# A change to a kernel

A Trainium2 kernel in raw Bass. Each change is traced through the code before it is run; then its result is given, and at the end why.

## The inputs

From the reference program:

~~~python
D_MODEL = 1024
BATCH = 1
SEQ = 512
DEPTH = 2
N_A_LAYERS = DEPTH // 2
N_B_LAYERS = DEPTH - N_A_LAYERS
D_SSM = D_MODEL
SSM_GROUP = 16
N_GROUPS = D_SSM // SSM_GROUP
STATE = 64
N_HEADS = 16
HEAD_DIM = 64
D_ATT = N_HEADS * HEAD_DIM
D_FF = 2816
CONV_W = 3
Q_BLOCK = 128
EPS = 1e-6
DT_MIN = 1e-3
DT_MAX = 1e-1
CTX_LEN = 256
GRID_W = 64
ROPE_BASE = 10000.0
GQA_HEADS = 8
GQA_KV_HEADS = 2
GQA_HEAD_DIM = 64
MLA_HEADS = 8
MLA_Q_RANK = 256
MLA_KV_RANK = 128
MLA_NOPE_DIM = 64
MLA_ROPE_DIM = 32
MLA_V_DIM = 64
ATTN_WIDTH = GQA_HEADS * GQA_HEAD_DIM + MLA_HEADS * MLA_V_DIM
ATTN_SPLITS = (GQA_HEADS * GQA_HEAD_DIM, GQA_KV_HEADS * GQA_HEAD_DIM, GQA_KV_HEADS * GQA_HEAD_DIM,
               MLA_Q_RANK, MLA_KV_RANK, MLA_ROPE_DIM, ATTN_WIDTH)
ATTN_IN = (GQA_HEADS + 2 * GQA_KV_HEADS) * GQA_HEAD_DIM + MLA_Q_RANK + MLA_KV_RANK + MLA_ROPE_DIM + ATTN_WIDTH
HY_WIDTH = D_MODEL
HY_ORDER = 2
HY_SHORT = 3
HY_BANDS = 16
HY_EMB = 1 + 2 * HY_BANDS
HY_FFN = 64
def setup_inputs(seed=0):
    out = dict(first_inputs(seed))
    for name, value in second_inputs(seed + 1).items():
        if name != "x":
            out[name + "_2"] = value
    return out
def setup_inputs(seed=0):
    import zlib
    import numpy as np
    out = dict(_drawn_inputs(seed))
    spreads = {}
    factors = {'norm_mix': 5.403,
     'norm_ffn': 2.794,
     'norm_kv': 5.363,
     'norm_final': 2.871,
     'ssm_a_re': 8.0,
     'ssm_b_re': 3.208,
     'ssm_b_im': 3.172,
     'ssm_c_re': 3.218,
     'ssm_c_im': 3.164,
     'ffn_conv_b': 8.0,
     'ctx_2': 3.129,
     'ada_b_2': 4.483,
     'norm_w_2': 4.952,
     'attn_q_norm_2': 8.0,
     'attn_k_norm_2': 8.0,
     'mla_q_norm_2': 8.0,
     'mla_kv_norm_2': 8.0,
     'hy_conv_b_2': 21.495,
     'hy_ffn_b1_2': 4.393,
     'hy_ffn_b2_2': 3.472,
     'hy_freq_2': 8.0}
    for name, (base, spread) in spreads.items():
        noise = np.random.default_rng([zlib.crc32(name.encode()), seed]).standard_normal(out[name].shape)
        drawn = base * np.exp(spread * noise) if base else spread * noise
        out[name] = __import__('jax').numpy.asarray(drawn.astype(out[name].dtype))
    for name, factor in factors.items():
        out[name] = (out[name] * factor).astype(out[name].dtype)
    return out
~~~

## The kernel

This version passes the check below. Parts that the changes do not touch are left out, as marked.

~~~python
from contextlib import ExitStack
import numpy as np
import concourse.bass as bass
from concourse import mybir
ALU = mybir.AluOpType
# ... lines 6 to 11 stand in the diff
L = 512
LC = 256
LA = LC + L
F = 2816
FT = F // P
# ... lines 17 to 19 left out
NC_ = L // CH
HEADS = 16
HD = 64
# ... lines 23 to 28 stand in the diff
PI_MID = float(np.float32(TWO_PI - 6.28125))
PI_LO = float(np.float32(TWO_PI - 6.28125 - np.float64(np.float32(TWO_PI - 6.28125))))
ROUND = 12582912.0
PI_SAFE = 3.1415925
COLS = {}
# ... lines 34 to 42 left out
def build(nc, A, out, dbg=None):
    ctx = ExitStack()
    with ctx:
        def sb(name, w):
            return ctx.enter_context(nc.sbuf_tensor(name, [P, w], F32))
# ... lines 48 to 56 stand in the diff
        rms = sb("rms", L)
        scr = sb("scr", 4 * L)
# ... lines 59 to 65 stand in the diff
            return mats[:, MATS[n] * P:(MATS[n] + 1) * P]
        def col(n, i=0, r=P):
            return cols[0:r, COLS[n] + i:COLS[n] + i + 1]
# ... lines 69 to 77 stand in the diff
            "spec_in0", "spec_in1", "spec_used", "os_ready", "yw_dve", "yw_pool", "cs_ready", "zs_ready", "z_ready", "gate2",
            "out_done", "ctx_in", "dft_in", "phase", "kpe_ready", "qkv_ready", "arg_ready", "dbg")}
        freed, filled, last_release, tile = [0] * 8, [0] * 8, [None] * 8, {}
        turn = [0]
        def take(pe, key, bank=None, n=1, release=None):
            if bank is None:
                bank = turn[0] % 8
                turn[0] += 1
            for r in {last_release[b] for b in range(bank, bank + n)} - {None}:
                pe.wait_ge(*r)
            filled[bank] += 1
            if release is None:
                freed[bank] += 1
                release = (bank_free[bank], freed[bank])
            for b in range(bank, bank + n):
                last_release[b] = release
            assert key not in tile, key
            tile[key] = (bank, filled[bank], release)
            return psum[:, bank:bank + n, :] if n > 1 else psum[:, bank, :]
        def ps(key, n=1):
            b = tile[key][0]
            return psum[:, b:b + n, :] if n > 1 else psum[:, b, :]
        def full(key):
            return bank_full[tile[key][0]], tile[key][1]
        def free(key):
            return tile[key][2]
        def fills(ins, key):
# ... lines 105 to 122 stand in the diff
        P1, P2, XS, CAO = 0, 8192, 16384, 20544
        BA = bigv(P1, 8192).rearrange("p (r g m) -> p r g m", r=2, g=GH)
# ... lines 125 to 135 left out
        PW = sq[:, 1024:1600].rearrange("p (r j g) -> p r j g", r=2, j=9)
        RTMP = sq[:, 1600:1728].rearrange("p (a r g) -> p a r g", a=2, r=2)
        A8 = sq[:, 1728:1856].rearrange("p (a r g) -> p a r g", a=2, r=2)
        CC = scr[:, 0:1024].rearrange("p (r g h) -> p r g h", r=2, g=GH)
        CT = scr[:, 1024:2048].rearrange("p (r g h) -> p r g h", r=2, g=GH)
# ... lines 141 to 151 stand in the diff
        O = bigv(16384, 4096).rearrange("p (k t) -> p k t", k=KT)
        ZW = 1280
# ... lines 154 to 159 left out
        QM = bigv(0, 4096).rearrange("p (h t) -> p h t", h=8)
# ... lines 161 to 172 left out
        KPE = Hb[:, 0:LA]
# ... lines 174 to 187 left out
        OCS = sq[:, 0:1024].rearrange("p (a n) -> p a n", a=2)
# ... lines 189 to 217 left out
        def _(pe):
            n_sq = [0]
            nh = [0]
            def norm(name):
                src, n, m, _ = norm_src(name)
                o = take(pe, ("norm", name))
                for k in range(len(src)):
                    pe.wait_ge(S["sq_ready"], n_sq[0] + 1)
                    n_sq[0] += 1
                    i = pe.matmul(o[:, 0:n], mat(m), sq[:, (k % 4) * L:(k % 4) * L + n], start=k == 0,
                                  stop=k == len(src) - 1)
                    if k < len(src) - 1:
                        i.then_inc(S["sq_used"], 1)
                fills(i, ("norm", name))
            def x_release(base, m):
                return None if base is None else (S["x_ready"], base + m + 1)
            def lin(name, w, nb, src, kts=KT, wait=None, n=L, ms=2, x_base=None):
                for p_ in range(nb):
                    s, wp = panel(pe, w[p_][:, :], kts)
                    for m in range(ms):
                        key = (name, ms * p_ + m)
                        o = take(pe, key, release=x_release(x_base, ms * p_ + m))
                        for k in range(kts):
                            if wait and p_ == 0 and m == 0:
                                wait(k)
                            i = pe.matmul(o[:, 0:n], wp[:, k, m * P:(m + 1) * P], src(k), start=k == 0,
                                          stop=k == kts - 1)
                        fills(i, key)
                    panel_done(s, full(key))
            def h_wait(k):
                pe.wait_ge(S["h_ready"], nh[0] + k + 1)
            pe.wait_ge(S["consts_in"], 32)
            norm("mix0")
            for nb in range(4):
                s, wp = panel(pe, A["ssm_w_in"][nb][:, :], KT)
                for jt in range(2):
                    key = ("u", nb, jt)
                    o = take(pe, key)
                    for jj in range(2):
                        for k in range(KT):
                            if nb == 0 and jt == 0 and jj == 0:
                                h_wait(k)
# ... lines 260 to 265 left out
            for t in range(16):
                key = ("bt", t)
                o = take(pe, key)
                if t == 0:
                    pe.wait_ge(S["ba_ready"], 1)
# ... lines 271 to 274 left out
            for t in range(8):
                key = ("U", t)
                if t == 0:
                    for nb in range(4):
                        for jt in range(2):
                            pe.wait_ge(*free(("u", nb, jt)))
# ... lines 281 to 303 left out
            for t in range(16):
                key = ("K", t)
                o = take(pe, key)
                if t == 0:
                    pe.wait_ge(S["ca_ready"], 1)
# ... lines 309 to 316 left out
            pe.wait_ge(S["t_in"], 128)
            for t in range(8):
                key = ("Y", t)
                o = take(pe, key)
                if t == 0:
                    pe.wait_ge(S["x_states"], 1)
                for g_ in range(4):
                    gi = 4 * t + g_
                    for gh in range(2):
                        h0, g = gh * 64, gh * GH + gi
                        dst = o[h0:h0 + 64, g_ * P:(g_ + 1) * P]
# ... lines 328 to 333 left out
            for m in range(8):
# ... lines 335 to 337 left out
                if m == 0:
                    for t in range(8):
                        pe.wait_ge(*free(("Y", t)))
                for jo in range(CH):
                    i = pe.transpose(o[:, jo * 64:jo * 64 + 64], YTM[h0:h0 + 64, jo, ci * P:(ci + 1) * P],
                                     mat("ident")[h0:h0 + 64, h0:h0 + 64])
                fills(i, key)
# ... lines 345 to 383 stand in the diff
                for tp in range(2):
                    key = ("v", nb, tp)
                    o = take(pe, key)
# ... lines 387 to 395 left out
            lin("q", A["attn_w_q"], 4, lambda k: H[:, k, :], wait=h_wait)
# ... lines 397 to 399 left out
            def scores(h):
                key = ("z", h)
                o = take(pe, key, bank=3 * (h % 2), n=3)
                if h == 0:
                    pe.wait_ge(S["masks_ready"], 2)
# ... lines 405 to 422 left out
            def values(h):
                if h == 0:
                    for nb in range(4):
                        for tp in range(2):
                            pe.wait_ge(*free(("v", nb, tp)))
# ... lines 428 to 448 left out
            lin("wo", A["attn_w_o"], 4, lambda k: O[:, k, :], wait=o_wait, x_base=16)
# ... lines 450 to 452 left out
            pe.wait_ge(S["h_ready"], nh[0] + 16)
            nh[0] += 16
            norm("nw0")
            pe.wait_ge(S["h_ready"], nh[0] + 8)
# ... lines 457 to 459 left out
            s, wp = panel(pe, A["in_kv"][0][:, :], KT)
# ... lines 461 to 477 left out
            s, wp = panel(pe, A["in_ckv"][0][:, :], KT, width=160)
# ... lines 479 to 495 left out
            s, wp = panel(pe, A["mla_w_uq"][0][:, :], 2, width=768)
# ... lines 497 to 503 left out
            s, wp = panel(pe, A["mla_w_ukv"][0][:, :], 1, width=1024)
# ... lines 505 to 515 left out
            for h in range(9):
                key = ("rotm", h)
                o = take(pe, key)
                if h < 8:
                    pe.wait_ge(*free(("qm", h)))
                    src = QM[64:96, h, :]
                else:
                    pe.wait_ge(*free(("kpe", 1)))
                    src = KPE[64:96, LC:LA]
# ... lines 525 to 577 left out
            lin("wo2", A["attn_w_out"], 4, lambda k: G2[:, k, :], wait=o2_wait, x_base=32)
# ... lines 579 to 585 left out
            pe.wait_ge(S["hid_one"], 1)
# ... lines 587 to 614 left out
            for w in ("z0", "z1", "z2", "zg"):
                lin(w, A["hy_in"][4 * ("z0", "z1", "z2", "zg").index(w):], 4, lambda k: H[:, k, :],
                    wait=h_wait if w == "z0" else None)
# ... lines 618 to 669 left out
            lin("wo3", A["hy_w_out"], 4, lambda k: Z0[:, k, :], wait=z_wait, x_base=40)
            norm("final2")
        @block.sync
        def _(sp):
            def put(dst, src, s):
                sp.dma_start(dst, src).then_inc(S[s], 16)
            put(X[:, :, :], A["x"][:, :, :], "x_in")
            put(mats[:, :], A["mats"][:, :], "consts_in")
            put(cols[:, :], A["cols"][:, :], "consts_in")
# ... lines 679 to 688 stand in the diff
        @block.scalar
        def _(act):
# ... lines 691 to 697 left out
            def norm(name, ready=None):
                src, n, _, d = norm_src(name)
                for k, s in enumerate(src):
                    if ready:
                        ready(k)
                    if k >= 4:
                        act.wait_ge(S["sq_used"], n_used[0] + k - 3)
                    act.activation(sq[:, (k % 4) * L:(k % 4) * L + n], s, ACT.Square).then_inc(S["sq_ready"], 1)
                n_used[0] += len(src) - 1
                act.wait_ge(*full(("norm", name)))
                frees(act.activation(rms[:, 0:n], ps(("norm", name))[:, 0:n], ACT.Sqrt, bias=eps, scale=1.0 / d),
                      ("norm", name))
# ... lines 710 to 720 left out
            act.activation(SM[:, 3, :], SM[:, 2, :], ACT.Exp).then_inc(S["ssm_par_act"], 1)
            act.wait_ge(S["arg_ready"], 1)
            act.activation(SM[:, 6, :], SM[:, 4, :], ACT.Exp).then_inc(S["ssm_par_act"], 1)
            act.activation(SM[:, 7:9, :], SM[:, 9:11, :], ACT.Sin).then_inc(S["ssm_par_act"], 1)
# ... lines 725 to 746 left out
            act.wait_ge(S["t_zero"], 1)
            act.wait_ge(S["k_diag"], 2)
            for j in range(CH):
                act.dma_start(T[16 * j:16 * j + 16, :, 16 * j:P], KA[0:16, :, 0:P - 16 * j]).then_inc(S["t_in"], 16)
            act.wait_ge(S["t_in"], 128)
            for t in range(8):
                key = ("Y", t)
                act.wait_ge(*full(key))
                frees(act.activation(YTM[:, :, 64 * t:64 * t + 64].rearrange("p j (g h) -> p g j h", g=4),
                                     ps(key).rearrange("p (g j h) -> p g j h", g=4, j=CH), ACT.Gelu_apprx_tanh), key)
            for m in range(8):
# ... lines 758 to 774 stand in the diff
                        act.wait_ge(S["silu_ready"], FT * l + m - 1)
                    act.wait_ge(*full((f"up{l}", 2 * m)))
# ... lines 777 to 785 stand in the diff
            for t in range(8):
                key = ("k", t)
                act.wait_ge(*full(key))
                step(act.activation(KZ[0:64, 2 * t, :], ps(key)[0:64, :], ACT.Copy))
# ... lines 790 to 816 left out
            n_x[0] += 8
            ffn(1)
# ... lines 819 to 827 stand in the diff
            evac(("ka", 0), KA2[:, 0:LC], src=ps(("ka", 0))[:, 0:LC])
            evac(("ka", 1), KA2[:, LC:LA])
            for t2 in range(2):
                evac(("va", t2), VA[:, 3 * t2:3 * t2 + 3, :].rearrange("p s n -> p (s n)"), src=ps(("va", t2))[:, 0:384])
# ... lines 832 to 858 left out
            def sm_evac(n):
# ... lines 860 to 862 left out
                evac(("pt", n), PT[:, :, qt * P:(qt + 1) * P].rearrange("p (a s) n -> p a s n", a=2),
                     src=ps(("pt", n), 2)[:, :, 0:384].rearrange("p a (s n) -> p a s n", s=3))
# ... lines 865 to 879 left out
            norm("nw1", ready=x_wait)
# ... lines 881 to 896 left out
            def z_odd(o_, hf):
                for f in range(2):
                    u = 4 * o_ + 2 * hf + f
                    if u:
                        act.wait_ge(S["cs_ready"], 2 * u)
                        act.wait_ge(*free(("sp", u - 1, 0)))
                        act.wait_ge(*free(("sp", u - 1, 2)))
                    for a, i in ((1, 0), (3, 1)):
                        evac(("sp", u, a), OCS[:, i, :])
            def z_skip(o_, hf):
                for c in range(4):
# ... lines 908 to 911 left out
                    act.activation(rms[:, 0:L] if k % 2 else sq[:, 1024:1536], Z0[:, k, :], ACT.Copy,
                                   scale=col("skip", 8 * o_ + k)).then_inc(S["zs_ready"], 1)
# ... lines 914 to 925 left out
            norm("final2", ready=x_wait)
        @block.gpsimd
        def _(pool):
            steps = [0]
            def step(i):
                i.then_inc(S["pool_step"], 1)
                steps[0] += 1
            def own():
                pool.wait_ge(S["pool_step"], steps[0])
            pool.wait_ge(S["ssm_in"], 48)
            pool.wait_ge(S["pw_ready"], 1)
# ... lines 937 to 951 left out
            pool.dma_start(scr[0:16, 0:64], A["ssm_d"][:, :]).then_inc(S["d_in"], 16)
            pool.sem_inc(S["ca_ready"], 1)
            pool.wait_ge(*full(("bt", 15)))
            pool.memset(bigv(P1, 8192), 0.0).then_inc(S["t_zero"], 1)
            pool.wait_ge(S["d_in"], 16)
            dg = CT[0:16, :, :, :].rearrange("p r g h -> p (r g) h")
            pool.tensor_tensor(dg, mat("ident")[0:16, 0:16].rearrange("p (a h) -> p a h", a=1).broadcast_to([16, G, GS]),
                               scr[0:16, 0:64].rearrange("p (g a) -> p g a", a=1).broadcast_to([16, G, GS]), ALU.mult) \
                .then_inc(S["k_diag"], 1)
            for t in range(16):
# ... lines 962 to 978 stand in the diff
            pool.dma_start(XC[:, :, :], A["ctx"][:, :, :]).then_inc(S["ctx_in"], 16)
            pool.dma_start(ROPE[:, :, :], A["rope"][:, :, :]).then_inc(S["rope_in"], 16)
# ... lines 981 to 991 left out
            pool.dma_start(small[0:64, 0:128], A["hy_w12"][:, :]).then_inc(S["hid_in"], 16)
            pool.dma_start(EMB[0:33, :], A["emb"][:, :]).then_inc(S["hid_in"], 16)
            pool.dma_start(W3[0:65, :], A["hy_w3"][:, :]).then_inc(S["hid_in"], 16)
            pool.dma_start(DFT[:, :], A["dft"][:, :]).then_inc(S["dft_in"], 16)
            pool.dma_start(DEC[:, :, :], A["decay"][:, :, :]).then_inc(S["dec_in"], 16)
            pool.memset(HID[64:65, 1, :], 1.0).then_inc(S["hid_one"], 1)
# ... lines 998 to 1016 left out
            for u in range(8):
# ... lines 1018 to 1028 left out
                pool.wait_ge(*free(("sp", u, 0)))
                pool.wait_ge(*free(("sp", u, 2)))
# ... lines 1031 to 1043 left out
        def _(dve):
# ... lines 1045 to 1050 left out
            TT, TS, STT = dve.tensor_tensor, dve.tensor_scalar, dve.scalar_tensor_tensor
            def inv_rms(name):
                _, n, _, _ = norm_src(name)
                dve.wait_ge(*free(("norm", name)))
                step(dve.reciprocal(rms[:, 0:n], rms[:, 0:n]))
                own()
                return rms[:, 0:n]
            def norm(name, gain, dst, shift=None, sig="h_ready"):
                src, n, _, _ = norm_src(name)
                r = inv_rms(name)
                for k, s in enumerate(src):
                    if shift is None:
                        STT(dst(k), s if not name == "mix0" else s_perm(s), gain(k), r if not name == "mix0" else s_perm(r),
                            ALU.mult, ALU.mult).then_inc(S[sig], 1)
                    else:
                        step(STT(dst(k), s, gain(k), r, ALU.mult, ALU.mult))
                if shift is not None:
                    own()
                    for k in range(len(src)):
                        TS(dst(k), dst(k), shift(k), None, ALU.add).then_inc(S[sig], 1)
# ... lines 1071 to 1077 left out
            dve.tensor_copy(masks[:, 0, :], mat("ident")).then_inc(S["masks_ready"], 1)
            dve.tensor_copy(masks[:, 1, :], mat("later")).then_inc(S["masks_ready"], 1)
            src, n, _, _ = norm_src("mix0")
            r = inv_rms("mix0")
            for k in range(KT):
# ... lines 1083 to 1089 left out
                i.then_inc(S["h_ready"], 1)
# ... lines 1091 to 1093 left out
            dve.wait_ge(S["ssm_par_act"], 1)
# ... lines 1095 to 1118 left out
            dve.wait_ge(S["ssm_par_act"], 3)
# ... lines 1120 to 1128 left out
            for w in (1, 2, 4):
                lo = slice(1, 1 + w)
                hi = slice(1 + w, 1 + 2 * w)
# ... lines 1132 to 1139 left out
            dve.sem_inc(S["pw_ready"], 1)
# ... lines 1141 to 1179 left out
            dve.sem_inc(S["ba_ready"], 1)
# ... lines 1181 to 1193 left out
            dve.sem_inc(S["x_states"], 1)
# ... lines 1195 to 1197 left out
            for m in range(8):
# ... lines 1199 to 1204 left out
                TT(X[:, m, :], X[:, m, :], t, ALU.add).then_inc(S["x_ready"], 1)
            def add_x(name, gatecol=None):
                for m in range(8):
                    key = (name, m)
                    dve.wait_ge(*full(key))
# ... lines 1210 to 1246 stand in the diff
                    bv = cols[:, COLS[f"adab{l}"]:COLS[f"adab{l}"] + 24].rearrange("p (m a) -> p m a", a=1) \
                        .broadcast_to([P, 24, n])
                    nv = cols[:, COLS[f"nw{l}"]:COLS[f"nw{l}"] + 8].rearrange("p (m a) -> p m a", a=1) \
                        .broadcast_to([P, 8, n])
                    step(TT(av[:, :, 0:n], av[:, :, 0:n], bv, ALU.add))
                    own()
                    step(TS(av[:, 8:16, 0:n], av[:, 8:16, 0:n], 1.0, None, ALU.add))
# ... lines 1254 to 1266 stand in the diff
                    dve.wait_ge(S["conv_base"], FT * l + m + 1)
                    dve.wait_ge(*full(key))
                    step(STT(g[:, 1:L], z[:, 0:L - 1], col(f"conv{l}", FT + m), g[:, 1:L], ALU.mult, ALU.add))
                    own()
# ... lines 1271 to 1284 stand in the diff
                for tp in range(2):
                    key = ("v", nb, tp)
                    dve.wait_ge(*full(key))
                    frees(dve.tensor_copy(VT[:, 2 * tp:2 * tp + 2, nb * 256:nb * 256 + 256],
                                          ps(key).rearrange("p (s n) -> p s n", s=2)), key)
            norm("mix1", lambda k: col("mix1", k), lambda k: H[:, k, :])
            for h in range(HEADS + 2):
                if h < HEADS:
# ... lines 1293 to 1296 left out
                    STT(SP[h % 2], z, 0.0, LN_[h % 2], ALU.max, ALU.add).then_inc(S["sp_raw"], 1)
                if h >= 3 and h % 2 == 1:
                    key = ("o", (h - 3) // 2)
                    dve.wait_ge(*full(key))
                    frees(dve.tensor_copy(O[:, (h - 3) // 2, :], ps(key)), key)
# ... lines 1302 to 1308 stand in the diff
                    "cl": [CKV[:, LC:LA]]}
            gains = {"q": "qn", "kc": "kn", "kl": "kn", "cq": "mq", "cc": "mkv", "cl": "mkv"}
# ... lines 1311 to 1348 left out
            def sm_max(n):
# ... lines 1350 to 1355 left out
                TS(small[:, 576 + n % 4:577 + n % 4], mx, -sm_scale(n), None, ALU.mult).then_inc(S["neg_max"], 1)
            def sm_norm(n):
# ... lines 1358 to 1364 left out
                TS(PR[n % 3], PR[n % 3], r_, None, ALU.mult).then_inc(S["p_ready"], 1)
# ... lines 1366 to 1380 left out
            for i_ in range(2):
                dve.wait_ge(*full(("hid", i_)))
# ... lines 1383 to 1386 left out
                dve.wait_ge(*free(("hid", i_)))
# ... lines 1388 to 1396 left out
                TS(a, a, PI_SAFE, -PI_SAFE, ALU.min, ALU.max).then_inc(S["arg_ready"], 1)
            dve.wait_ge(S["dec_in"], 16)
            for u in range(4):
# ... lines 1400 to 1416 left out
                for t in range(4):
                    TT(FE[:, 0, t, :], FR[:, 0, t, 0:512], FR[:, 1, t, 0:512], ALU.add).then_inc(S["evod"], 1)
                    TT(FE[:, 1, t, :], FR[:, 0, t, 0:512], FR[:, 1, t, 0:512], ALU.subtract).then_inc(S["evod"], 1)
# ... lines 1420 to 1464 left out
            def z_product(o_, hf):
                for f in range(2):
# ... lines 1467 to 1475 left out
                    oc, os_ = OCS[:, 0, :], OCS[:, 1, :]
# ... lines 1477 to 1479 left out
                    TT(CS[:, 1, 0:512], ps(ks[2]), os_, ALU.add).then_inc(cs_, 1)
# ... lines 1481 to 1495 left out
                    TT(YW[:, f, 1, :], PD[:, 0:512], PD[:, 512:1024], ALU.subtract).then_inc(S["yw_dve"], 1)
# ... lines 1497 to 1519 left out
def _panels(w, width=256):
    r, c = w.shape
    return w.reshape(r // P, P, c // width, width).transpose(2, 1, 0, 3).reshape(c // width, P, r // P * width)
# ... lines 1523 to 1579 left out
def layouts(i):
# ... lines 1581 to 1584 left out
    def ssm(v):
        v = v.reshape(2, GH, ST, -1)
        return v.transpose(0, 2, 1, 3).reshape(P, GH, -1)
    dt = np.repeat(g("ssm_log_dt")[0][:, None], ST, axis=1)
    a["ssm_a"] = np.stack([ssm(g("ssm_a_re")[0])[:, :, 0], ssm(g("ssm_a_im")[0])[:, :, 0], ssm(dt)[:, :, 0]], axis=1)
    a["ssm_b"] = np.stack([ssm(g("ssm_b_re")[0]), ssm(g("ssm_b_im")[0])], axis=1)
# ... lines 1591 to 1604 stand in the diff
    a["attn_w_o"] = _panels(g("attn_w_o")[0])
    win = g("attn_w_in_2")[0]
    heads = np.arange(512).reshape(2, 4, 64).transpose(1, 0, 2).reshape(-1)
    a["in_q"] = _panels(win[:, heads])
# ... lines 1609 to 1653 left out
~~~

## The check

Each version is built for the chip and then run in the instruction-level simulator with its race detector on. The run must end, and the outputs must be finite and agree with the reference within bounds. A version can fail by a data race, a semaphore race, a deadlock, NaN or inf, wrong values, a read of memory that it has not written, or a refusal by the build. The simulator fills memory that was never written with NaN and refuses most reads of bytes that still belong to an earlier tile. The race detector takes semaphore waits and drains, with what follows from them, as order. Queue order serves between TensorE's matmuls and transposes, except in the row-tile case below; on another engine it does not order a compute instruction's write after an earlier compute instruction's read, whatever the distance. It also counts as data races, when nothing orders them, two engines on one PSUM bank and 32-partition quadrant, reads included; two matmuls from different row tiles of one tiling mode into one bank and quadrant; and two Pool instructions in which different Q7 cores both read or both write the same 16 partitions, the cores being counted from each operand's start partition. A wait on an engine's compute instruction covers its earlier compute instructions. Most reads of SBUF or PSUM bytes last written under another tensor's name are refused, padding included.

## Change 1, to the kernel above

~~~diff
--- before.py
+++ after.py
@@ -6,6 +6,7 @@
 ACT = mybir.ActivationFunctionType
 AX = mybir.AxisListType
 F32 = mybir.dt.float32
+F32R = mybir.dt.float32r
 P = 128
 D = 1024
 KT = D // P
@@ -23,6 +24,9 @@
 EPS = 1e-6
 PANEL = 8 * 256
 SLOTS = 4
+HALF = KT * P
+HALVES = 2 * FT + 3 * KT
+BIG = 29760
 FB = L // 2
 TWO_PI = 2.0 * np.pi
 PI_HI = float(np.float32(6.28125))
@@ -48,9 +52,6 @@
         def sem(name):
             return ctx.enter_context(nc.semaphore(name))
         X = sb("X", KT * L)[:, :].rearrange("p (k t) -> p k t", k=KT)
-        Hb = sb("Hb", KT * L)
-        H = Hb[:, :].rearrange("p (k t) -> p k t", k=KT)
-        ring = sb("ring", SLOTS * PANEL)
         mats = sb("mats", len(MATS) * P)
         cols = sb("cols", NCOLS)
         sq = sb("sq", 4 * L)
@@ -59,7 +60,17 @@
         ada = sb("ada", 2 * 48)
         small = sb("small", 640)
         masks = ctx.enter_context(nc.sbuf_tensor("masks", [P, 2, P], mybir.dt.bfloat16))
-        big = sb("big", 29760)
+        with nc.sbuf_tensor("Hb", [P, KT * L], F32) as Hb, nc.sbuf_tensor("ring", [P, SLOTS * PANEL], F32) as ring, \
+                nc.sbuf_tensor("big", [P, BIG], F32) as big:
+            pass
+        with nc.sbuf_tensor("h_hi", [P, KT * L], F32R) as h_hi, nc.sbuf_tensor("raw", [P, 4 * HALF], F32) as raw, \
+                nc.sbuf_tensor("h_lo", [P, KT * L], F32R) as h_lo, nc.sbuf_tensor("f_hi", [P, FT * L], F32R) as f_hi, \
+                nc.sbuf_tensor("f_lo", [P, FT * L], F32R) as f_lo, nc.sbuf_tensor("w_hi", [P, 2 * HALF], F32R) as w_hi, \
+                nc.sbuf_tensor("w_lo", [P, 2 * HALF], F32R) as w_lo, \
+                nc.sbuf_tensor("ffn_buf", [P, BIG - 2 * FT * L - 4 * HALF], F32) as ffn_buf:
+            pass
+        ctx.enter_context(nc.sbuf_tensor("rest", [P, KT * L + SLOTS * PANEL + BIG], F32))
+        H = Hb[:, :].rearrange("p (k t) -> p k t", k=KT)
         psum = ctx.enter_context(nc.psum_tensor("psum", [P, 8, 512], F32))
         spec = nc.dram_tensor("spec", [2, 2, 2, P, 2048], F32, kind="Internal").ap()
         def mat(n):
@@ -69,9 +80,10 @@
         bank_full = [sem(f"bank_full{b}") for b in range(8)]
         bank_free = [sem(f"bank_free{b}") for b in range(8)]
         slot_full = [sem(f"slot_full{s}") for s in range(SLOTS)]
+        raw_full = [sem(f"raw_full{s}") for s in range(4)]
         S = {n: sem(n) for n in (
             "consts_in", "x_in", "ssm_in", "sq_ready", "sq_used", "h_ready", "x_ready", "dve_step", "act_step",
-            "pool_step", "ssm_par_act", "ba_ready", "pw_ready", "hid_one", "d_in", "ada_in0", "ada_in1", "ada_in2", "ada_step", "ada_sums", "masks_ready", "ca_ready", "bt_ready", "x_states", "k_diag", "t_zero", "t_in",
+            "pool_step", "ssm_par_act", "ba_ready", "pw_ready", "hid_one", "d_in", "ada_in0", "ada_in1", "w_hi", "w_lo", "w_read", "h_raw", "h_hi", "h_lo", "gated", "gate_hi", "ada_step", "ada_sums", "masks_ready", "ca_ready", "bt_ready", "x_states", "k_diag", "t_zero", "t_in",
             "panel_read", "conv_base", "silu_ready", "kz_zero", "ln_ready", "sp_raw", "sp_ready", "cum_done",
             "w_ready", "pv_done", "s_lat", "ada_ready", "rope_in", "roped", "rot_used", "km_ready", "neg_max",
             "p_raw", "p_ready", "pt_used", "hid_in", "hid_ready", "dec_in", "absr", "abs_used", "abs_sum", "evod", "inv_ready", "spec_out",
@@ -105,18 +117,37 @@
             ins.then_inc(bank_full[tile[key][0]], 1)
         def frees(ins, key):
             ins.then_inc(bank_free[tile[key][0]], 1)
-        loads, occupant, loaded = [], [None] * SLOTS, [0] * SLOTS
+        loads, occupant, loaded, ring_turn = [], [[] for _ in range(SLOTS)], [0] * SLOTS, [0]
         def panel(pe, src, kts, width=256):
-            s = len(loads) % SLOTS
-            loads.append([src, s, kts * width, occupant[s]])
-            occupant[s] = None
+            s = ring_turn[0] % SLOTS
+            ring_turn[0] += 1
+            loads.append([src, ring[:, s * PANEL:s * PANEL + kts * width], slot_full[s], occupant[s]])
             loaded[s] += 16
             pe.wait_ge(slot_full[s], loaded[s])
             return s, ring[:, s * PANEL:s * PANEL + kts * width].rearrange("p (k n) -> p k n", k=kts)
         def panel_done(s, after):
-            occupant[s] = after
+            occupant[s] = [after]
+        raw_loads, half_read, raw_after = [], [], [None] * 4
+        def half_panel(pe, src, kts):
+            n = len(half_read)
+            after = raw_after[n % 4] if n % (HALVES) < 4 else [(S["w_lo"], n - 3)]
+            loads.append([src, raw[:, (n % 4) * HALF:(n % 4) * HALF + kts * P], raw_full[n % 4], after])
+            pe.wait_ge(S["w_lo"], n + 1)
+            at = (n % 2) * HALF
+            return [w[:, at:at + kts * P].rearrange("p (k n) -> p k n", k=kts) for w in (w_hi, w_lo)]
+        def enter_ffn():
+            for i in range(4):
+                raw_after[i] = occupant[i // 2]
+        def leave_ffn(h_read):
+            n = len(half_read)
+            occupant[0] = occupant[1] = [(S["w_lo"], n)]
+            occupant[2] = occupant[3] = [h_read]
+            ring_turn[0] = 0
         def sm_scale(n):
             return (HD ** -0.5) if n < 32 else 96 ** -0.5
+        def half_cols(n):
+            q = n % HALVES - 2 * FT
+            return (FT - 2 * KT) * P if q >= 0 and q % 3 == 2 else HALF
         block = ctx.enter_context(nc.Block())
         def bigv(at, w):
             return big[:, at:at + w]
@@ -141,11 +172,12 @@
         BRAW = bigv(P2, 1024).rearrange("p (r g h) -> p r g h", r=2, g=GH)
         BTMP = bigv(P2 + 1024, 1024).rearrange("p (r g h) -> p r g h", r=2, g=GH)
         SM = small[:, :].rearrange("p (a g) -> p a g", g=32)
-        FA = bigv(0, FT * L).rearrange("p (k t) -> p k t", k=FT)
-        CONVG = bigv(FT * L, 2 * L).rearrange("p (k t) -> p k t", k=2)
-        ADW = [bigv(13312 + PANEL * i, PANEL).rearrange("p (k n) -> p k n", k=KT) for i in range(3)]
-        ADS = [bigv(13312 + 3 * PANEL + 3072 * i, 3072) for i in range(3)]
-        SILU = bigv(FT * L + 2 * L, 2 * L).rearrange("p (k t) -> p k t", k=2)
+        HHI, HLO = (h[:, :].rearrange("p (k t) -> p k t", k=KT) for h in (h_hi, h_lo))
+        FHI, FLO = (f[:, :].rearrange("p (k t) -> p k t", k=FT) for f in (f_hi, f_lo))
+        CONVG = ffn_buf[:, 0:2 * L].rearrange("p (k t) -> p k t", k=2)
+        SILU = ffn_buf[:, 2 * L:4 * L].rearrange("p (k t) -> p k t", k=2)
+        ADW = [v.rearrange("p (k n) -> p k n", k=KT) for v in (ffn_buf[:, 4 * L:4 * L + HALF], sq[:, 0:HALF])]
+        ADS = sq[:, HALF:HALF + 4 * 2 * P].rearrange("p (s v n) -> p s v n", s=4, v=2)
         KZ = bigv(0, 8192).rearrange("p (h t) -> p h t", h=HEADS)
         VT = bigv(8192, 4096).rearrange("p (s n) -> p s n", s=4)
         Q = bigv(12288, 4096).rearrange("p (k t) -> p k t", k=KT)
@@ -345,39 +377,62 @@
             def yt_wait(k):
                 pe.wait_ge(*free(("YT", k)))
             lin("glu", A["ssm_w_glu"], 8, lambda k: YT[:, k, :], wait=yt_wait)
+            def ada_turn(j):
+                key = ("ada", j)
+                o = take(pe, key)
+                pe.wait_ge(S["ada_sums"], j + 1)
+                for v in range(1 + (j < 24)):
+                    i = pe.transpose(o[:, v * P:(v + 1) * P], ADS[:, j % 4, v, :], mat("ident"))
+                fills(i, key)
             def ffn(l):
                 norm(f"ffn{l}")
-                lin(f"up{l}", A[f"ffn_w_up{l}"], FT, lambda k: H[:, k, :], wait=h_wait)
-                nh[0] += 8
-                for nb in range(4):
-                    keys = [(f"down{l}", 2 * nb + m) for m in range(2)]
-                    os_ = [take(pe, k_, release=x_release(8 + 16 * l, k_[1])) for k_ in keys]
+                enter_ffn()
+                for t in range(2 * FT):
+                    key = (f"up{l}", t)
+                    o = take(pe, key)
+                    hi, lo = half_panel(pe, A[f"ffn_w_up{l}"][t][:, :], KT)
+                    for k in range(KT):
+                        if t == 0:
+                            pe.wait_ge(S["h_hi"], KT * l + k + 1)
+                        pe.matmul(o, hi[:, k, :], HHI[:, k, :], start=k == 0, stop=False)
+                        pe.matmul(o, lo[:, k, :], HHI[:, k, :], start=False, stop=False)
+                    for k in range(KT):
+                        if t == 0:
+                            pe.wait_ge(S["h_lo"], KT * l + k + 1)
+                        i = pe.matmul(o, hi[:, k, :], HLO[:, k, :], start=False, stop=k == KT - 1)
+                    fills(i, key)
+                    half_read.append(full(key))
+                    if l == 0 and t >= 3 and t % 2:
+                        ada_turn(t - 3)
+                        ada_turn(t - 2)
+                if l == 0:
+                    ada_turn(42)
+                    ada_turn(43)
+                for m in range(KT):
+                    key = (f"down{l}", m)
+                    o = take(pe, key, release=x_release(8 + 16 * l, m))
                     for kc in range(3):
-                        kn = min(8, FT - 8 * kc)
-                        s, wp = panel(pe, A[f"ffn_w_down{l}"][nb][:, kc * PANEL:kc * PANEL + kn * 256], kn)
-                        for m in range(2):
-                            for k in range(kn):
-                                kk = 8 * kc + k
-                                if nb == 0 and m == 0:
-                                    pe.wait_ge(*free((f"up{l}", 2 * kk + 1)))
-                                i = pe.matmul(os_[m], wp[:, k, m * P:(m + 1) * P], FA[:, kk, :], start=kk == 0,
-                                              stop=kk == FT - 1)
-                            if kc == 2:
-                                fills(i, keys[m])
+                        kn = min(KT, FT - KT * kc)
+                        hi, lo = half_panel(pe, A[f"ffn_w_down{l}"][m][:, kc * HALF:kc * HALF + kn * P], kn)
+                        for k in range(kn):
+                            kk = KT * kc + k
+                            if m == 0:
+                                pe.wait_ge(S["gated"], FT * l + kk + 1)
+                            pe.matmul(o, hi[:, k, :], FHI[:, kk, :], start=kk == 0, stop=False)
+                            pe.matmul(o, lo[:, k, :], FHI[:, kk, :], start=False, stop=False)
+                            i = pe.matmul(o, hi[:, k, :], FLO[:, kk, :], start=False, stop=kk == FT - 1)
                         if kc < 2:
-                            i.then_inc(S["panel_read"], 1)
-                        panel_done(s, (S["panel_read"], 8 * l + 2 * nb + kc + 1) if kc < 2 else full(keys[1]))
+                            i.then_inc(S["w_read"], 1)
+                            half_read.append((S["w_read"], 16 * l + 2 * m + kc + 1))
+                        else:
+                            fills(i, key)
+                            half_read.append(full(key))
+                    if l == 0 and m < 2:
+                        ada_turn(44 + 2 * m)
+                        ada_turn(45 + 2 * m)
+                leave_ffn(full((f"up{l}", 2 * FT - 1)))
             ffn(0)
             norm("kv")
-            pe.wait_ge(S["ada_sums"], 36)
-            for i_ in range(3):
-                for t in range(6):
-                    key = ("ada", i_, t)
-                    o = take(pe, key)
-                    for q in range(4):
-                        i = pe.transpose(o[:, q * P:(q + 1) * P], ADS[i_][:, (4 * t + q) * P:(4 * t + q + 1) * P],
-                                         mat("ident"))
-                    fills(i, key)
             lin("k", A["kv_k"], 4, lambda k: H[:, k, :], wait=h_wait)
             for nb in range(4):
                 s, wp = panel(pe, A["kv_v"][nb][:, :], KT)
@@ -679,10 +734,10 @@
             put(SM[:, 0:3, :], A["ssm_a"][:, :, :], "ssm_in")
             put(BRAW[:, :, :, :], A["ssm_b"][:, :, :, :], "ssm_in")
             put(CC[:, :, :, :], A["ssm_c"][:, :, :, :], "ssm_in")
-            for src, s, w, after in loads:
-                if after is not None:
-                    sp.wait_ge(*after)
-                sp.dma_start(ring[:, s * PANEL:s * PANEL + w], src).then_inc(slot_full[s], 16)
+            for src, dst, landed, after in loads:
+                for w in after:
+                    sp.wait_ge(*w)
+                sp.dma_start(dst, src).then_inc(landed, 16)
             sp.wait_ge(S["out_done"], 8)
             put(out[:, :, :], X[:, :, :], "phase")
             sp.wait_ge(S["phase"], 16)
@@ -758,17 +813,36 @@
                 key = ("YT", m)
                 evac(key, YT[:, m, :].rearrange("p (c j) -> p j c", j=CH),
                      src=ps(key).rearrange("p (j c) -> p j c", j=CH))
+            def split_hi(n):
+                act.wait_ge(raw_full[n % 4], 16 * (n // 4 + 1))
+                if n % HALVES == 0:
+                    act.wait_ge(*full(("Y", 7) if n == 0 else ("o", 7)))
+                if n >= 2:
+                    act.wait_ge(*half_read[n - 2])
+                w = half_cols(n)
+                act.activation(w_hi[:, (n % 2) * HALF:(n % 2) * HALF + w], raw[:, (n % 4) * HALF:(n % 4) * HALF + w],
+                               ACT.Copy).then_inc(S["w_hi"], 1)
             for m in range(8):
+                if m == 7:
+                    split_hi(0)
+                    split_hi(1)
                 if m >= 2:
                     act.wait_ge(*free(("glu", 2 * (m - 2))))
                 evac(("glu", 2 * m + 1), scr[:, (m % 2) * L:(m % 2 + 1) * L], func=ACT.Sigmoid)
             def ffn(l):
+                n0 = HALVES * l
+                if l:
+                    split_hi(n0)
+                    split_hi(n0 + 1)
                 norm(f"ffn{l}", ready=x_wait)
                 n_x[0] += 8
+                for k in range(KT):
+                    act.wait_ge(S["h_raw"], KT * l + k + 1)
+                    act.activation(HHI[:, k, :], scr[:, (k % 4) * L:(k % 4 + 1) * L], ACT.Copy).then_inc(S["h_hi"], 1)
                 def silu(m):
                     act.wait_ge(*free((f"up{l}", 2 * m)))
                     if m >= 2:
-                        act.wait_ge(*free((f"up{l}", 2 * (m - 2) + 1)))
+                        act.wait_ge(S["gated"], FT * l + m - 1)
                     act.activation(SILU[:, m % 2, :], CONVG[:, m % 2, :], ACT.Silu).then_inc(S["silu_ready"], 1)
                 for m in range(FT):
                     if m >= 2:
@@ -777,9 +851,13 @@
                     act.activation(CONVG[:, m % 2, :], ps((f"up{l}", 2 * m)), ACT.Identity,
                                    bias=col(f"conv{l}", 3 * FT + m), scale=col(f"conv{l}", 2 * FT + m)) \
                         .then_inc(S["conv_base"], 1)
+                    split_hi(n0 + 2 * m + 2)
                     if m >= 1:
                         silu(m - 1)
+                    split_hi(n0 + 2 * m + 3)
                 silu(FT - 1)
+                for n in range(n0 + 2 * FT + 2, n0 + HALVES):
+                    split_hi(n)
             ffn(0)
             norm("kv", ready=x_wait)
             act.wait_ge(S["kz_zero"], 1)
@@ -819,9 +897,9 @@
             norm("final", ready=x_wait)
             n_x[0] += 8
             act.wait_ge(S["ctx_in"], 16)
-            act.wait_ge(S["h_ready"], 48)
+            act.wait_ge(S["h_ready"], 32)
             norm("ctx")
-            act.wait_ge(S["h_ready"], 56)
+            act.wait_ge(S["h_ready"], 40)
             norm("nw0")
             for t in range(4):
                 evac(("qa", t), QA[:, t, :])
@@ -962,17 +1040,26 @@
                 pool.wait_ge(*free(("K", t)))
             pool.wait_ge(S["k_diag"], 1)
             pool.tensor_tensor(KA[0:16, :, 0:16], KA[0:16, :, 0:16], dg, ALU.add).then_inc(S["k_diag"], 1)
-            for m in range(16):
-                pool.wait_ge(*full(("glu", m)))
-            for n in range(24):
-                if n >= 3:
-                    q = n - 3
-                    pool.wait_ge(S["ada_sums"], 2 * q + 2 if q < 12 else 24 + q - 12 + 1)
-                pool.dma_start(bigv(13312 + PANEL * (n % 3), PANEL), A[f"ada_w{n // 12}"][n % 12][:, :]) \
-                    .then_inc(S[f"ada_in{n % 3}"], 16)
+            def split_lo(n):
+                pool.wait_ge(S["w_hi"], n + 1)
+                w, at = half_cols(n), (n % 2) * HALF
+                pool.tensor_tensor(w_lo[:, at:at + w], raw[:, (n % 4) * HALF:(n % 4) * HALF + w],
+                                   w_hi[:, at:at + w].bitcast(F32), ALU.subtract).then_inc(S["w_lo"], 1)
+            for n in range(HALVES):
+                split_lo(n)
+                j = n - 2
+                if 0 <= j < 48:
+                    if j == 1:
+                        pool.wait_ge(*free(("norm", "ffn0")))
+                    if j >= 2:
+                        pool.wait_ge(S["ada_sums"], j - 1)
+                    pool.dma_start(ADW[j % 2], A[f"ada_w{j // 24}"][j % 24][:, :].rearrange("p (k n) -> p k n", k=KT)) \
+                        .then_inc(S[f"ada_in{j % 2}"], 16)
             for m in range(8):
                 pool.wait_ge(*full(("down0", m)))
             pool.memset(bigv(0, 8192), 0.0).then_inc(S["kz_zero"], 1)
+            for n in range(HALVES, 2 * HALVES):
+                split_lo(n)
             pool.wait_ge(S["x_ready"], 32)
             for m in range(8):
                 pool.wait_ge(*full(("down1", m)))
@@ -1210,37 +1297,36 @@
                     i = TT(X[:, m, :], ps(key), X[:, m, :], ALU.add) if gatecol is None else \
                         STT(X[:, m, :], ps(key), gatecol(m), X[:, m, :], ALU.mult, ALU.add)
                     i.then_inc(S["x_ready"], 1)
-            ADA = [(0, 0), (0, 1), (1, 0)]
             used = [0]
-            def ada_panel(n):
-                l, p_ = n // 12, n % 12
-                if n == 0:
+            def ada_sum(j):
+                if j == 0:
                     dve.wait_ge(S["s_lat"], 1)
-                dve.wait_ge(S[f"ada_in{n % 3}"], 16 * (n // 3 + 1))
+                if j >= 4:
+                    dve.wait_ge(*full(("ada", j - 4)))
+                dve.wait_ge(S[f"ada_in{j % 2}"], 16 * (j // 2 + 1))
+                nv = 1 + (j < 24)
                 for k in range(KT):
-                    for v in range(2 - l):
-                        acc = ADS[2 * l + v][:, p_ * 256:p_ * 256 + 256]
+                    for v in range(nv):
+                        acc = ADS[:, j % 4, v, :]
                         sv = small[:, 616 + 2 * k + v:617 + 2 * k + v]
                         if k:
-                            dve.wait_ge(S["ada_step"], used[0] - (1 if l == 0 and (k < KT - 1 or v == 0) else 0))
-                            i = STT(acc, ADW[n % 3][:, k, :], sv, acc, ALU.mult, ALU.add)
+                            dve.wait_ge(S["ada_step"], used[0] - (nv - 1))
+                            i = STT(acc, ADW[j % 2][:, k, :], sv, acc, ALU.mult, ALU.add)
                         else:
-                            i = TS(acc, ADW[n % 3][:, k, :], sv, None, ALU.mult)
-                        if k < KT - 1:
+                            i = TS(acc, ADW[j % 2][:, k, :], sv, None, ALU.mult)
+                        if k == KT - 1 and v == nv - 1:
+                            i.then_inc(S["ada_sums"], 1)
+                        else:
                             i.then_inc(S["ada_step"], 1)
                             used[0] += 1
-                        else:
-                            i.then_inc(S["ada_sums"], 1)
+            def ada_reduce(j):
+                l, m, nv, key = j // 24, j % 24, 1 + (j < 24), ("ada", j)
+                dve.wait_ge(*full(key))
+                av = ada[:, 48 * l + 2 * m:48 * l + 2 * m + nv]
+                frees(dve.tensor_reduce(av, ps(key)[:, 0:nv * P].rearrange("p (v n) -> p v n", v=nv), AX.X, ALU.add), key)
             def ada_finish():
-                for i_, (l, v) in enumerate(ADA):
-                    for t in range(6):
-                        key = ("ada", i_, t)
-                        dve.wait_ge(*full(key))
-                        av = ada[:, 48 * l:48 * l + 48].rearrange("p (m c) -> p c m", c=2)[:, v, 4 * t:4 * t + 4]
-                        frees(dve.tensor_reduce(av, ps(key).rearrange("p (q n) -> p q n", q=4), AX.X, ALU.add), key)
-                for i_, (l, v) in enumerate(ADA):
-                    for t in range(6):
-                        dve.wait_ge(*free(("ada", i_, t)))
+                for j in range(48):
+                    dve.wait_ge(*free(("ada", j)))
                 for l in range(2):
                     n = 2 - l
                     av = ada[:, 48 * l:48 * l + 48].rearrange("p (m c) -> p m c", c=2)
@@ -1254,13 +1340,30 @@
                     own()
                     step(TT(av[:, 8:16, 0:n], av[:, 8:16, 0:n], nv, ALU.mult))
                     own()
-            def ffn(l, beside=None):
-                norm(f"ffn{l}", lambda k: col(f"ffn{l}", k), lambda k: H[:, k, :])
+            def ffn(l):
+                r = inv_rms(f"ffn{l}")
+                def split_h(k):
+                    dve.wait_ge(S["h_hi"], KT * l + k + 1)
+                    TT(HLO[:, k, :], scr[:, (k % 4) * L:(k % 4 + 1) * L], HHI[:, k, :].bitcast(F32), ALU.subtract) \
+                        .then_inc(S["h_lo"], 1)
+                for k in range(KT):
+                    if k >= 4:
+                        dve.wait_ge(S["h_lo"], KT * l + k - 3)
+                    STT(scr[:, (k % 4) * L:(k % 4 + 1) * L], X[:, k, :], col(f"ffn{l}", k), r, ALU.mult, ALU.mult) \
+                        .then_inc(S["h_raw"], 1)
+                    if k >= 1:
+                        split_h(k - 1)
+                split_h(KT - 1)
                 def gate(m):
                     dve.wait_ge(S["silu_ready"], FT * l + m + 1)
                     key = (f"up{l}", 2 * m + 1)
                     dve.wait_ge(*full(key))
-                    frees(TT(FA[:, m, :], ps(key), SILU[:, m % 2, :], ALU.mult), key)
+                    g = SILU[:, m % 2, :]
+                    frees(TT(g, ps(key), g, ALU.mult), key)
+                    dve.wait_ge(*free(key))
+                    dve.tensor_copy(FHI[:, m, :], g).then_inc(S["gate_hi"], 1)
+                    dve.wait_ge(S["gate_hi"], FT * l + m + 1)
+                    TT(FLO[:, m, :], g, FHI[:, m, :].bitcast(F32), ALU.subtract).then_inc(S["gated"], 1)
                 for m in range(FT):
                     key = (f"up{l}", 2 * m)
                     g, z = CONVG[:, m % 2, :], ps(key)
@@ -1271,14 +1374,20 @@
                     frees(STT(g[:, 2:L], z[:, 0:L - 2], col(f"conv{l}", m), g[:, 2:L], ALU.mult, ALU.add), key)
                     if m >= 1:
                         gate(m - 1)
-                    if beside is not None:
-                        beside(m)
+                    if l == 0:
+                        for j in (2 * m, 2 * m + 1):
+                            if j >= 4:
+                                ada_reduce(j - 4)
+                            ada_sum(j)
                 gate(FT - 1)
-                if beside is not None:
-                    for n in range(FT, 24):
-                        beside(n)
+                if l == 0:
+                    for j in range(2 * FT, 48):
+                        ada_reduce(j - 4)
+                        ada_sum(j)
+                    for j in range(44, 48):
+                        ada_reduce(j)
                 add_x(f"down{l}")
-            ffn(0, ada_panel)
+            ffn(0)
             norm("kv", lambda k: col("kv", k), lambda k: H[:, k, :])
             ada_finish()
             for nb in range(4):
@@ -1302,7 +1411,7 @@
             add_x("wo")
             ffn(1)
             norm("final", lambda k: col("final", k), lambda k: X[:, k, :])
-            dve.wait_ge(S["h_ready"], 48)
+            dve.wait_ge(S["h_ready"], 32)
             norm("ctx", lambda k: adac(0, 1, k, 1), lambda k: HA[:, k, 0:LC], shift=lambda k: adac(0, 0, k, 1))
             norm("nw0", lambda k: adac(0, 1, k), lambda k: HA[:, k, LC:LA], shift=lambda k: adac(0, 0, k))
             outs = {"kc": [KA2[:, 0:LC]], "kl": [KA2[:, LC:LA]], "cq": [CQ[:, 0, :], CQ[:, 1, :]], "cc": [CKV[:, 0:LC]],
@@ -1591,14 +1700,14 @@
     a["ssm_c"] = np.stack([ssm(g(n)[0].transpose(0, 2, 1)) for n in ("ssm_c_re", "ssm_c_im")], axis=1)
     a["ssm_d"] = g("ssm_d")[0].T
     a["ssm_w_in"] = _panels(g("ssm_w_in")[0])
-    def paired(w):
+    def paired(w, width=256):
         r, c = w.shape
-        return _panels(w.reshape(r, 2, c // 256, P).transpose(0, 2, 1, 3).reshape(r, c))
+        return _panels(w.reshape(r, 2, c // 256, P).transpose(0, 2, 1, 3).reshape(r, c), width)
     a["ssm_w_glu"] = paired(g("ssm_w_glu")[0])
     for l in range(2):
-        a[f"ffn_w_up{l}"] = paired(g("ffn_w_up")[l])
-        a[f"ffn_w_down{l}"] = _panels(g("ffn_w_down")[l])
-        a[f"ada_w{l}"] = _panels(g("ada_w_2")[l])
+        a[f"ffn_w_up{l}"] = paired(g("ffn_w_up")[l], P)
+        a[f"ffn_w_down{l}"] = _panels(g("ffn_w_down")[l], P)
+        a[f"ada_w{l}"] = _panels(g("ada_w_2")[l], P)
     a["kv_k"] = _panels(g("kv_w")[:, :D])
     a["kv_v"] = _panels(g("kv_w")[:, D:])
     a["attn_w_q"] = _panels(g("attn_w_q")[0])
~~~

### Trace

1. Hunks in order.
- F32R, HALF=1024, HALVES=2·22+3·8=68 and BIG are added.
- Hb, ring and big are opened and closed. h_hi, raw, h_lo, f_hi, f_lo, w_hi, w_lo and ffn_buf are laid over the same bytes, and `rest` holds the space.
- Semaphores: raw_full ×4, w_hi, w_lo, w_read, h_raw, h_hi, h_lo, gated, gate_hi; ada_in2 goes.
- `panel` uses ring_turn and lists of waits; half_panel, enter_ffn, leave_ffn and half_cols are new.
- Views HHI/HLO/FHI/FLO, CONVG, SILU; ADW partly and ADS wholly in sq.
- PE: 128-column FFN tiles of three F32R products; ada transposes interleaved.
- SP: a generic load loop. ACT: split_hi, HHI copies. Pool: split_lo and ada DMAs; the glu waits go.
- DVE: ada_sum/ada_reduce per 128 columns, split_h, FHI/FLO. h_ready constants drop by 16. Host panels are 128 wide.

2. Layout. Old words: 4096+8192+29760=42048. New: 4096+4096+4096+11264+11264+2048+2048+3136=42048. So h_hi lies on Hb, raw on ring slots 0 and 1, h_lo on slots 2 and 3, f_hi/f_lo on big 0..22528, w_hi from 22528, w_lo from 24576, ffn_buf from 26624. ADW[0] ends at 3072 of 3136. No growth. The handles are used after their contexts close; the printed lines show no check against that.

3. Are bytes read under a stale name? HHI is written by ACT, HLO by DVE, raw by SP, w_hi by ACT, w_lo by Pool, all before PE reads. The short down chunk writes 768 columns: half_cols gives (22−16)·128 at q%3==2, and kc=2 reads 6·128. After the FFN, H is rewritten by norm("kv"), ring by new DMAs, KZ by the memset. Every printed read has its writer.

4. Raw slots. Half n goes to n%4. For n<4 the load waits `occupant[i // 2]`. Slot 0 was last used by glu panel 4, so full(("glu",9)). For n=4 it waits w_lo≥1, for n=67 w_lo≥64. Pool's subtract follows ACT's read through `pool.wait_ge(S["w_hi"], n + 1)`, so both readers are done. 68%4=0, so the second FFN keeps the count 16·(n//4+1).

5. w_hi/w_lo slots. split_hi(n) waits half_read[n-2]. For n=2 that is full(up 0), and PE had waited w_lo 1 first, so Pool's read of w_hi is covered too. split_lo(n) follows w_hi n+1, so it inherits PE's read of the old w_lo. n=46 waits w_read≥1, n=48 waits full(down 0). For n=68, half_read[66] is down0 m=7 kc=1, w_read 16; the last one in l=1 has 16+14+2=32. Closed.

6. First write to w_hi during glu: Pool's waits on all glu tiles vanish. The early write has `("Y", 7)` full. CAO starts at 20544 and covers 22528 on; its use ends with the Y products as far as the printed lines show. Where YT and YTM lie is left out. f_hi, f_lo and ffn_buf are written only after the ffn norm, behind all glu matmuls in PE order. For l=1 the wait is full(("o",7)), and O at 16384..20480 is below w_hi.

7. Could ACT stall at glu m=7? split_hi(0) needs glu 9, whose bank needs glu 1, evacuated at m=0. Glu 11, for raw 2, needs only earlier evacuations. No cycle.

8. scr ring. STT k≥4 waits h_lo k−3, meaning split_h(k−4) finished; that one waited h_hi k−3, so ACT's read is done too. At k=4 split_h(0) is already issued. STT-to-TT read-after-write goes through h_raw and h_hi. Earlier scr readers from glu are behind x_ready and the norm. Sound.

9. ada chain, first trips. Pool issues j=0 after split_lo(2), which needs ACT's split_hi(2) after up 0; j=1 after split_lo(3), needing up 1. DVE at m=0 sums 0 and 1. PE at t=3 needs ada_sums 2: met. Middle, m=2: DVE does gate(1), reduce(0), sum(4); the j=4 DMA follows split_lo(6), needing split_hi(6) after up 4, and j=5 needs up 5. PE runs up 4 and up 5 before ada 2. up 7 reuses up 3's bank, freed by gate(1) ahead of the sums. No circle.

10. Last trips. Pool's j=44 follows split_lo(46), needing w_read 1 from down m=0 kc=0, which needs gated up to 8. DVE runs gate(21) before sum(44), so kc=2 (gated 22) completes. j=46 needs full(down 0), issued before ada_turn(44). j=47 needs half_read[47], down m=1 kc=0, after ada_turn(45), which needs only sums 46. Then sum(47) and ada_turn(46),(47).

11. Banks there, eight turns back: down0←ada38, ada44←ada39, down1←up43, ada46←ada40, down2←ada42, down4←down0 (x_ready 9). add_x starts after ada_reduce(47), and nothing before it needs x_ready. Closed.

12. ADS and ADW in sq. ADW[1] waits free(("norm","ffn0")); ADS is written after inv_rms. Reuse waits full(ada j−4) and ada_sums j−1. Squares of norm("kv") wait x_ready, after DVE has seen ada 47. ada_step: nv=2, k=1, v=0 has used=2 and waits 1; nv=1 waits all. The output columns 48l+2m+v match "(m c)".

13. Gate. TT into g, wait on its own free, copy to FHI, gate_hi, then FLO with gated. silu(m) waits gated m−1, so slot m%2 is released after its last read. PE waits gated kk+1 at m=0. Closed.

14. Ring handover. Slots 0 and 1 wait w_lo n=68(136), slots 2 and 3 wait full(up 43), the last HLO read. `loaded` persists although ring_turn restarts, so slot_full targets stay right.

15. h_ready: mix0, kv, mix1, final make 32, ctx 40; PE's nh loses its two eights. Does any unprinted line hold an absolute h_ready or panel_read count? Those lines are left out.

16. Operands. Both matmul operands are F32R, N=512 in one bank, PSUM fp32. TensorE writes land in issue order, as the Trainium skill's PSUM page states, so start on the first product and stop on the last is one group; ada transposes go to other banks after `fills`. Pool touches SBUF only, from partition 0. hi·hi+lo·hi+hi·lo drops only lo·lo. Host panels: 44 up tiles alternate halves, as keys 2m and 2m+1 expect; down is 2816 wide per tile.

17. Semaphores and tensors share the names h_hi, h_lo, w_hi, w_lo; whether the builder minds is not shown.

18. No printed line yields a failure. The riskiest new access is ACT's early write to w_hi while glu runs, closed by the Y 7 and o 7 waits together with the half_read chain. The aliasing handles and the unseen lines remain as risk. The forecast is a pass.

Verdict before the run: it passes the check (chance of passing: 77 in 100).

### Result

The version passed the check.

## Why change 1 passed

A near version deadlocked:

~~~text
DeadlockException: Deadlock detected!
simulate(): machine quiescent with 49 timeline(s) still parked — deadlock:
  core 0 I-11069: parked on SemWait { wait: SyncWait { sync_type: semaphore, id: 106, ant_name: Some("bank_full6"), wait_mode: sem_ge_imm, wait_value: Some(41), wait_reg: None }, receive_overhead_ns: 8 }
  core 0 I-14123: parked on SemWait { wait: SyncWait { sync_type: semaphore, id: 129, ant_name: Some("h_ready"), wait_mode: sem_ge_imm, wait_value: Some(48), wait_reg: None }, receive_overhead_ns: 11 }
[cut]
~~~

From that version to this one:

~~~diff
--- before.py
+++ after.py
@@ -898,7 +898,7 @@
             n_x[0] += 8
             act.wait_ge(S["ctx_in"], 16)
-            act.wait_ge(S["h_ready"], 48)
+            act.wait_ge(S["h_ready"], 32)
             norm("ctx")
-            act.wait_ge(S["h_ready"], 56)
+            act.wait_ge(S["h_ready"], 40)
             norm("nw0")
             for t in range(4):
@@ -1412,5 +1412,5 @@
             ffn(1)
             norm("final", lambda k: col("final", k), lambda k: X[:, k, :])
-            dve.wait_ge(S["h_ready"], 48)
+            dve.wait_ge(S["h_ready"], 32)
             norm("ctx", lambda k: adac(0, 1, k, 1), lambda k: HA[:, k, 0:LC], shift=lambda k: adac(0, 0, k, 1))
             norm("nw0", lambda k: adac(0, 1, k), lambda k: HA[:, k, LC:LA], shift=lambda k: adac(0, 0, k))
~~~

The easiest place to break was the absolute `h_ready` count. Before the change six DVE norms raised it by 8 each before the context norm: mix0, ffn0, kv, mix1, ffn1, final, so 48. The new `ffn` signals `h_raw`, `h_hi` and `h_lo` instead, which removes 16 and leaves 32. The context norm then brings the count to 40.

The lines that keep it right are `act.wait_ge(S["h_ready"], 32)`, `act.wait_ge(S["h_ready"], 40)` and `dve.wait_ge(S["h_ready"], 32)`. PE counts through `nh[0]`: 24 after mix0, kv and mix1, then `nh[0] + 16` is 40, since the diff takes `nh[0] += 8` out of PE's `ffn`.

The near version kept 48, 56 and 48. Its message shows I-14123 parked on `h_ready` at 48. DVE parks on that value before its own context norm, whose increments would raise the count, so 32 is final. ACT waits for the same 48. The `bank_full6` wait at 41 is likely a consequence; the message does not name its engine. The rule comes from the code and the message: a wait is met only if the increments that do not themselves depend on it can reach its value.

On a chip. No chip run of this version is shown, and a pass in the simulator leaves that open.

The trace in hindsight. Step 15 decided it: "mix0, kv, mix1, final make 32, ctx 40", which recounts as 4·8 and 5·8, and it noted that PE's relative count loses its two eights. The near version failed on exactly this count. Step 18 named the early `w_hi` write as the riskiest access instead; its closing waits stand in the code. The pass settles, for this checker, the doubts of step 2 (handles used after their contexts close) and step 17 (semaphores and tensors sharing names), and the left-out lines that step 15 queried. Step 6 also rested on left-out lines, for where YT and YTM lie.

To carry over. When a change moves a stage's signals to new semaphores, recount every later wait with an absolute value on the old one, above all where the waiting engine itself makes the missing increments.
